# A change to a kernel

A Trainium2 kernel in raw Bass. Each change is traced through the code before it is run; then its result is given, and at the end why.

## The inputs

From the reference program:

~~~python
D_MODEL = 1024
BATCH = 1
SEQ = 512
DEPTH = 2
HEAD_DIM = 64
MLA_HEADS = 6
MLA_NOPE = 64
MLA_ROPE = 32
MLA_V = 64
MLA_QK = MLA_NOPE + MLA_ROPE
Q_LORA = 256
KV_LORA = 128
SWA_HEADS = 6
SWA_KV_HEADS = 2
SWA_GROUP = SWA_HEADS // SWA_KV_HEADS
WINDOW = 128
SB_HEADS = 4
BLOCK = 128
NUM_BUCKETS = 32
MAX_DISTANCE = 128
D_FF = 2816
ROPE_THETA = 10000.0
EPS = 1e-6
MLA_WIDTH = MLA_HEADS * MLA_V
SWA_WIDTH = SWA_HEADS * HEAD_DIM
SB_WIDTH = SB_HEADS * HEAD_DIM
D_MIX = MLA_WIDTH + SWA_WIDTH + SB_WIDTH
IN_SIZES = (Q_LORA, KV_LORA, MLA_ROPE,
            SWA_HEADS * HEAD_DIM, SWA_KV_HEADS * HEAD_DIM, SWA_KV_HEADS * HEAD_DIM,
            3 * SB_HEADS * HEAD_DIM)
D_IN = Q_LORA + KV_LORA + MLA_ROPE + (SWA_HEADS + 2 * SWA_KV_HEADS) * HEAD_DIM + 3 * SB_HEADS * HEAD_DIM
GRID_W = 64
CTX_LEN = 256
D_MIX_2 = D_MODEL
ATT_W = D_MIX_2 // 2
N_HEADS = ATT_W // HEAD_DIM
N_KV_HEADS = 2
GQA_GROUP = N_HEADS // N_KV_HEADS
KV_W = N_KV_HEADS * HEAD_DIM
CONV_K = 31
def setup_inputs(seed=0):
    out = dict(first_inputs(seed))
    for name, value in second_inputs(seed + 1).items():
        if name != "x":
            out[name + "_2"] = value
    return out
def setup_inputs(seed=0):
    import zlib
    import numpy as np
    out = dict(_drawn_inputs(seed))
    spreads = {}
    factors = {'q_a_norm': 5.783,
     'mla_q_norm': 6.277,
     'mla_k_norm': 6.503,
     'swa_q_norm': 5.161,
     'swa_k_norm': 5.638,
     'sinks': 8.0,
     'ctx_2': 4.221,
     'b_ada_2': 5.412,
     'norm_g_2': 8.0,
     'attn_sink_2': 8.0,
     'conv_b_2': 8.0,
     'conv_ln_g_2': 8.0,
     'conv_ln_b_2': 8.0,
     'b_four_2': 8.0,
     'final_g_2': 2.735}
    for name, (base, spread) in spreads.items():
        noise = np.random.default_rng([zlib.crc32(name.encode()), seed]).standard_normal(out[name].shape)
        drawn = base * np.exp(spread * noise) if base else spread * noise
        out[name] = __import__('jax').numpy.asarray(drawn.astype(out[name].dtype))
    for name, factor in factors.items():
        out[name] = (out[name] * factor).astype(out[name].dtype)
    return out
~~~

## The kernel

This version passes the check below. Parts that the changes do not touch are left out, as marked.

~~~python
import numpy as np
import concourse.bass as bass
import concourse.mybir as mybir
from concourse.alu_op_type import AluOpType as ALU
ACT = mybir.ActivationFunctionType
F32 = mybir.dt.float32
F32R = mybir.dt.float32r
I32 = mybir.dt.int32
AX = mybir.AxisListType.X
P = 128
D = 1024
KC = D // P
S = 512
NB = S // P
DEPTH = 2
EPS = 1e-6
D_FF = 2816
FC = D_FF // P
HD = 64
QL, KVL, ROPE = 256, 128, 32
QK = 96
# ... lines 22 to 25 left out
CTX = 256
NCB = CTX // P
B2_H, B2_G = 8, 4
CONV_K = 31
NEG = -1e30
MOD_W, MOD_ADA = 2 * 72, 2 * 24
FIRST_W, FIRST_ADA = 26, 4
FIRST_PE_W = 6
UP_W1 = 4
UP_W2, UP_ADA2 = 2, 2
LAYER_W = (UP_W1 + UP_W2) * (FC // 2)
# ... lines 37 to 51 left out
V2 = dict(ng=0, cw=8, cb=70, lg=72, lb=74, fb=76)
# ... lines 53 to 68 left out
class Queue:
    def __init__(self, prog, eng, name):
        self.prog, self.eng, self.done, self.seen = prog, eng, Counter(prog.nc, name), {}
        self.holder = prog.nc.alloc_semaphore(name + "_hold") if name == "sp_done" else None
    def need(self, *marks):
        for m in marks:
            if m is None:
                continue
            if isinstance(m, (list, tuple)):
                self.need(*m)
                continue
            c = m.counter
            old = self.seen.get(c)
            if old and old[1] == m.coef and old[0] >= m.const:
                continue
            if m.coef == 0 and m.const <= 0:
                continue
            self.seen[c] = (m.const, m.coef)
            self.eng.wait_ge(c.sem, m.const if m.coef == 0 else self.prog.reg * m.coef + m.const)
            if m.coef and self.holder:
                self.eng.sem_inc(self.holder, 1)
    def run(self, ins):
        ins.then_inc(self.done.sem, 1)
        self.done.const += 1
        return self.prog.mark(self.done)
    def load(self, counter, dst, src):
        self.eng.dma_start(dst, src).then_inc(counter.sem, 16)
# ... lines 96 to 100 left out
        self.pe = Queue(self, nc.tensor, "pe_done")
# ... lines 102 to 154 left out
def skewed(items, stages):
    for t in range(len(items) + len(stages) - 1):
        for s, stage in enumerate(stages):
            if 0 <= t - s < len(items):
                stage(items[t - s], t - s)
def build(nc, A, out):
    g = Prog(nc)
    pe, act, dve, sp = g.pe, g.act, g.dve, g.sp
    PE, SC, VE, GP = nc.tensor, nc.scalar, nc.vector, nc.gpsimd
    def exp_ln_tables():
        SC.preload_act_table_set("natural_log_exp_and_others")
    def silu_tables():
        SC.preload_act_table_set("silu_and_others")
# ... lines 168 to 170 left out
    def carve(base, size, items):
        made, off = [], 0
        for name, shape, dt in items:
            made.append(nc.alloc_sbuf_tensor_at(name, list(shape), dt, offset=base + off))
            off += (int(np.prod(shape[1:])) * 4 + 31) // 32 * 32
        assert off <= size, (items[0][0], off, size)
        return made
# ... lines 178 to 180 left out
    mods = sb("mods", [P, FIRST_W + DEPTH * LAYER_W])
# ... lines 182 to 184 left out
    vec2 = [sb(f"vec2_{l}", [P, V2_N]) for l in range(DEPTH)]
# ... lines 186 to 189 left out
    mod = [sb(f"mod{i}", [P, 24]) for i in range(4)]
    gain = [sb(f"gain{i}", [P, KC]) for i in range(4)]
# ... lines 192 to 194 left out
    sq = [sb(f"sq{i}", [P, S]) for i in range(2)]
    tmp = [sb(f"tmp{i}", [P, S]) for i in range(2)]
    rstd = [sb(f"rstd{i}", [P, S]) for i in range(2)]
    base = (nc.sbuf_base if isinstance(nc.sbuf_base, int) else nc.sbuf_base())
    base = (base + 63) // 64 * 64
    KB = 1024
    r_xs, r_stage, r_ring, r_misc = base, base + 32 * KB, base + 40 * KB, base + 72 * KB
    r_arena = base + 88 * KB
    T5_AT = 44 * KB
    arena_size = nc.sbuf_top - r_arena if isinstance(nc.sbuf_top, int) else nc.sbuf_usable_end - r_arena
    xh, xl = carve(r_xs, 32 * KB, [("xh", [P, KC, S], F32R), ("xl", [P, KC, S], F32R)])
    (stage,) = carve(r_stage, 8 * KB, [("stage", [P, 2, D], F32)])
    wh, wl = carve(r_ring, 32 * KB, [("wh", [P, 4, D], F32R), ("wl", [P, 4, D], F32R)])
    ah, al, mstage = carve(r_misc, 16 * KB, [("ah", [P, 2, S], F32R), ("al", [P, 2, S], F32R),
                                             ("mstage", [P, 2, D], F32)])
    (hid,) = carve(r_arena, arena_size, [("hid", [P, FC, S], F32)])
    (wuq, wukv, cq, kpe, _, va, qs, ks, vt, qc, kc, bias) = carve(r_arena, arena_size, [
# ... lines 212 to 214 left out
        ("bias", [P, NB, SWA_H, P], F32)])
    (otok,) = carve(r_arena, 16 * KB, [("otok", [P, NB, D], F32)])
    t5n, t5clamp, t5step, t5sum, posrow, relT, relD, poscol, poscolf = carve(r_arena + T5_AT, arena_size - T5_AT, [
        ("t5n", [P, NB, P], F32), ("t5_clamp", [P, S], F32), ("t5_step", [P, S], F32),
        ("t5_sum", [P, SWA_H, S], F32), ("t5_posrow", [P, S], I32), ("t5_table", [P, N_BUCKETS * SWA_H], F32),
        ("t5_delta", [P, N_BUCKETS * SWA_H], F32), ("t5_poscol", [P, NB], I32), ("t5_poscolf", [P, NB], F32)])
    FIRST_SLOTS = 8
    mfirst, afirst = carve(r_arena, T5_AT, [("mfirst", [P, FIRST_SLOTS, D], F32),
                                            ("afirst", [P, FIRST_W - FIRST_PE_W, P], F32)])
    qf, kf, pr = carve(r_xs, 32 * KB, [("qf", [P, MLA_H, S], F32), ("kf", [P, MLA_H, S], F32),
# ... lines 225 to 242 stand in the diff
    pr2, pt2, otc = carve(r_xs, 32 * KB, [("pr2", [P, 3, 640], F32), ("pt2", [P, 2, 640], F32),
                                          ("otc", [P, NCB, 512], F32)])
    ps = [nc.alloc_psum_tensor(f"ps{i}", [P, 512], F32) for i in range(8)]
    free = [None] * 8
    def C(name, n=P, p0=0, p1=P):
        return cst[p0:p1, CST[name]:CST[name] + n]
# ... lines 249 to 252 left out
    units = dict(n=0, stage_free=[None, None], ring_free=[None] * 4)
    def prep(src):
# ... lines 255 to 258 left out
        landed = sp.load(stage_in[s], stage[:, s, :], src)
# ... lines 260 to 266 left out
    def product(dst, r, xhs, xls, n=KC, chunks=None):
        for k in range(n):
# ... lines 269 to 273 left out
            last = PE.matmul(dst, b, xhs[:, k, :], start=False, stop=(k == n - 1))
        return last
    mod_state = dict(n=0, free=[None, None], acc=[None] * 8)
    def chunk_sums(tile, sums):
        last = {}
# ... lines 279 to 288 left out
    def first_mod_tile(src, t, col, on_pe):
# ... lines 290 to 292 left out
        if on_pe:
            pe.need(landed)
            for k in range(KC):
                ins = PE.matmul(ps[6][:, 3 * col:3 * col + 3], mfirst[:, s, k * P:(k + 1) * P],
# ... lines 297 to 314 left out
    def mod_columns(n, sums):
        pe.need(sums, free[6])
        for j in range(n):
            ins = PE.matmul(ps[6][:, j:j + 1], mod_acc(j), C("ones", 1), start=True, stop=True)
        m = pe.run(ins)
        for j in range(n):
            mod_state["acc"][j] = m
        return m
    def rms_rstd(ss_ap, width, out_ap, *need):
        act.need(*need)
        m = act.run(SC.activation(out_ap, ss_ap, ACT.Ln, bias=eps_col[0:ss_ap.shape[0], :], scale=1.0 / width))
        act.need(m)
        return m, act.run(SC.activation(out_ap, out_ap, ACT.Exp, scale=-0.5))
    eps_col = small[:, 95:96]
    norm_state = dict(sq=[None, None], tmp=[None, None], rs=[None, None], act_sq={})
    def square(k, src, n, x_ready):
        act.need(x_ready, norm_state["sq"][k % 2])
        norm_state["act_sq"][k] = act.run(SC.activation(sq[k % 2][:, 0:n], src[:, k, :], ACT.Square))
    def add_square(k, n, bank):
        if k == 0:
            pe.need(free[bank])
        pe.need(norm_state["act_sq"][k])
        m = pe.run(PE.matmul(ps[bank][:, 0:n], C("ones"), sq[k % 2][:, 0:n], start=(k == 0), stop=(k == KC - 1)))
        norm_state["sq"][k % 2] = norm_state["sum"] = m
    def sum_squares(src, n, bank, x_ready=None):
# ... lines 340 to 350 stand in the diff
        for k in range(KC + 1):
            if k < KC:
                dve.need(norm_state["tmp"][k % 2])
                scaled[k] = dve.run(VE.scalar_tensor_tensor(t_of(k), src[:, k, :], gn[:, k:k + 1], rs, ALU.mult,
                                                            ALU.mult))
                act.need(scaled[k])
                high[k] = act.run(SC.activation(H[:, k, :], t_of(k), ACT.Identity, bias=shift[:, k:k + 1]))
            if k:
                j = k - 1
                dve.need(high[j], scaled[j])
                l = dve.run(VE.scalar_tensor_tensor(L[:, j, :], t_of(j), shift[:, j:j + 1],
                                                    H[:, j, :].bitcast(F32), ALU.add, ALU.subtract))
                norm_state["tmp"][j % 2] = [high[j], l]
                chunks.append(l)
        norm_state["rs"][slot] = l
        return chunks
    def first_load(dst, src):
        return sp.load(misc_in, dst, src)
# ... lines 369 to 389 left out
    for t, (tile, col, pe_tile) in enumerate(first):
        marks[pe_tile] = first_mod_tile(A["wmod"][tile], t, col, pe_tile)
        if t == FIRST_SLOTS:
            x_in = sp.load(misc_in, x[:, :, :], A["xT"])
    pe.need(marks[False])
    for j in range(FIRST_W - FIRST_PE_W):
        ins = PE.matmul(ps[7][:, j:j + 1], afirst[:, j, :], C("ones", 1), start=True, stop=True)
# ... lines 397 to 403 left out
    for quarter, table in ((0.0, sin1), (np.pi / 2, cos1)):
        dve.need(ang_m, m)
        m = dve.run(VE.tensor_scalar(fold[:, :], ang[:, :], float(1 / (2 * np.pi)), float(quarter / (2 * np.pi)),
                                     ALU.mult, ALU.add))
# ... lines 408 to 412 left out
        m = dve.run(VE.scalar_tensor_tensor(fold[:, :], turns[:, :], -TWO_PI_PARTS[0], ang[:, :], ALU.mult, ALU.add))
        for part in TWO_PI_PARTS[1:]:
            dve.need(m)
            m = dve.run(VE.scalar_tensor_tensor(fold[:, :], turns[:, :], -part, fold[:, :], ALU.mult, ALU.add))
        dve.need(m)
        m = dve.run(VE.tensor_scalar(fold[:, :], fold[:, :], float(quarter), float(np.float32(3.1415925)),
                                     ALU.add, ALU.min))
        dve.need(m)
        m = dve.run(VE.tensor_scalar(fold[:, :], fold[:, :], float(np.float32(-3.1415925)), None, ALU.max))
        act.need(m)
        s = act.run(SC.activation(table[:, :], fold[:, :], ACT.Sin))
        dve.need(s)
        m = s
    dve.need(first_done)
    first = ps[6][:, 0:3 * (FIRST_PE_W + FIRST_ADA)].rearrange("p (t v) -> p t v", v=3)
    dve.run(VE.tensor_copy(mods[:, 0:FIRST_PE_W], first[:, 0:FIRST_PE_W, 0]))
    dve.run(VE.tensor_copy(mods_ada[:, 0:FIRST_ADA, :], first[:, FIRST_PE_W:, 1:3]))
    dve.run(VE.tensor_copy(mods[:, FIRST_PE_W:FIRST_W], ps[7][:, 0:FIRST_W - FIRST_PE_W]))
    gp_in = nc.alloc_semaphore("gp_in")
    gp_done = nc.alloc_semaphore("gp_done")
    bias_stored = nc.alloc_semaphore("bias_stored")
    scratch = nc.dram_tensor("bias_scratch", [SWA_H, P, NB * P], F32, kind="Internal").ap()
    gp = dict(n=0)
    def gp_run(ins):
        ins.then_inc(gp_done, 1)
        gp["n"] += 1
# ... lines 439 to 448 left out
    gp_run(GP.tensor_tensor(t5n[:, 1:NB, :], posf_row[:, 0:NB - 1, :], posf_row[:, 1:NB, :], ALU.subtract))
    gp_run(GP.affine_select(out=t5n[:, :, :], in_=t5n[:, :, :], compare_op=ALU.is_gt, fill=0.0, base=0,
                            pattern=[[0, NB], [1, P]], channel_multiplier=-1))
    gp_run(GP.tensor_tensor(t5n[:, :, :], t5n[:, :, :], posf_row, ALU.add))
    for b in range(NB):
        gp_run(GP.tensor_scalar(t5n[:, b, :], t5n[:, b, :], -1.0, poscolf[:, b:b + 1], ALU.mult, ALU.add))
    gp_run(GP.tensor_tensor(relD[:, SWA_H:], relT[:, SWA_H:], relT[:, :-SWA_H], ALU.subtract))
    n_row = t5n[:, :, :].rearrange("p b k -> p (b k)")
    for b, thr in enumerate(t5_thresholds(), start=1):
        gp_run(GP.tensor_scalar(t5clamp[:, :], n_row, float(thr), float(thr - 1), ALU.min, ALU.max))
        for h in range(SWA_H):
            d = b * SWA_H + h
            dst = t5sum[:, h, :] if b == 1 else t5step[:, :]
            gp_run(GP.tensor_scalar(dst, t5clamp[:, :], float(1 - thr), relD[:, d:d + 1], ALU.add, ALU.mult))
            if b > 1:
                gp_run(GP.tensor_tensor(t5sum[:, h, :], t5sum[:, h, :], t5step[:, :], ALU.add))
    for h in range(SWA_H):
        gp_run(GP.tensor_scalar(t5sum[:, h, :], t5sum[:, h, :], 1.0, relT[:, h:h + 1], ALU.mult, ALU.add))
        gp_run(GP.affine_select(out=t5sum[:, h, 0:P], in_=t5sum[:, h, 0:P], compare_op=ALU.is_ge, fill=NEG, base=0,
# ... lines 468 to 476 stand in the diff
        dve.need(need)
        m = dve.run(VE.tensor_tensor(dstL, src, bmod[:, bass.ds(bias0, n)], ALU.add))
        if half:
            dve.need(m)
            m = dve.run(VE.tensor_scalar(dstL, dstL, 0.5, None, ALU.mult))
        return m
    def make_mod(dstL, dstG, src, bias0, n, gains, need):
        m = mod_part(dstL[:, 0:n], n, src, bias0, need)
        dve.need(m)
        return dve.run(VE.scalar_tensor_tensor(dstG[:, :], dstL[:, 8:16], 1.0, gains, ALU.add, ALU.mult))
    def w_cols(tile, n):
        return mods[:, bass.ds(tile, n)]
    def ffn(unit_row, down_row, round_w, w0, ada0, gate, gate_tile, chunks, following, after_up):
        round_a = 4 - round_w
        silu_tables()
        st = dict(hidden=None)
        tbuf = list(norm_state["tmp"])
        mod_state["acc"] = [norm_state["sq"][j // 4] for j in range(8)]
        def up(i, last=False):
# ... lines 496 to 543 left out
        def split_hidden(k, j):
            src = hid[:, bass.ds(k, 1), :].rearrange("p a n -> p (a n)")
# ... lines 546 to 549 left out
        def down(k, j, first=False, last=False, nxt=None):
# ... lines 551 to 557 left out
            for m in range(KC):
# ... lines 559 to 561 left out
                ins = PE.matmul(ps[m][:, :], b, ah[:, j, :], start=False, stop=last, skip_group_check=True)
# ... lines 563 to 588 left out
    def turn(dst_ap, bank, src_of, n, need):
        pe.need(free[bank], *need)
        for c in range(n):
            ins = PE.transpose(ps[bank][:, c * P:(c + 1) * P], src_of(c), C("ident"))
        return pe.run(ins)
    def mixer1(l, gate, chunks, following):
# ... lines 595 to 606 left out
        n_in = len(IN1_COLS)
        sqf, rsf, tf = list(norm_state["sq"]), list(norm_state["rs"]), list(norm_state["tmp"])
        ssb = (6, 7)
        def in_a(t, _):
# ... lines 611 to 620 left out
        def in_b(t, _):
            bank, m, s = t % 4, T[t], t % 2
            psb = ps[bank]
            act.need(m)
            if t < 3:
                free[bank] = act.run(SC.activation(cq[:, t, :], psb[:, :], ACT.Copy))
            elif t == 3:
                free[bank] = act.run(SC.activation(kpe[HD:QK, :], psb[HD:QK, :], ACT.Copy))
            elif t < 8:
                act.need(sqf[s])
                T[t, "sq"] = act.run(SC.activation(sq[s][:, :], psb[:, :], ACT.Square))
            elif t in (8, 13, 14):
                act.need(tf[s])
                T[t, "v"] = act.run(SC.activation(tmp[s][:, :], psb[:, :], ACT.Copy))
                free[bank] = T[t, "v"]
            elif t < 11:
                free[bank] = act.run(SC.activation(qc[:, t - 9, :], psb[:, :], ACT.Copy, scale=HD ** -0.5))
            else:
                free[bank] = act.run(SC.activation(kc[:, t - 11, :], psb[:, :], ACT.Copy))
        def in_c(t, _):
            bank, s = t % 4, t % 2
            if 4 <= t < 8:
                b = ssb[s]
                pe.need(T[t, "sq"], free[b])
                m = pe.run(PE.matmul(ps[b][:, :], C("blk"), sq[s][:, :], start=True, stop=True))
                sqf[s] = m
                act.need(rsf[s])
                m1, rs = rms_rstd(ps[b][:, :], HD, rstd[s][:, :], m)
                free[b] = m1
                dst = qs[:, t - 4, :] if t < 7 else ks[:, :]
                gcol = qgain if t < 7 else vec1[:, V1["sk"]:V1["sk"] + 1]
                dve.need(rs, T[t], qg_m)
                m = dve.run(VE.scalar_tensor_tensor(dst, ps[bank][:, :], gcol, rstd[s][:, :], ALU.mult, ALU.mult))
                free[bank] = rsf[s] = m
            elif t in (8, 13, 14):
                b = 4 + s
                m = turn(None, b, lambda c: tmp[s][:, c * P:(c + 1) * P], NB, [T[t, "v"]])
                tf[s] = m
                col = {8: 0, 13: 128, 14: 256}[t]
                dve.need(m)
                free[b] = dve.run(VE.tensor_copy(vt[:, :, col:col + P],
                                                 ps[b][:, :].rearrange("p (b n) -> p b n", b=NB)))
        qgain, mqgain = small[:, 0:1], small[:, 1:2]
        dve.need(h_ready)
        dve.run(VE.tensor_scalar(qgain, vec1[:, V1["sq"]:V1["sq"] + 1], HD ** -0.5, None, ALU.mult))
# ... lines 666 to 673 left out
        for j, (c0, n, width, gcol) in enumerate(((0, 2, QL, "qa"), (2, 1, KVL, "kva"))):
# ... lines 675 to 680 left out
            m1, rs = rms_rstd(ps[b][:, :], width, rstd[j][:, :], m)
# ... lines 682 to 704 left out
        free[5], kr_ready = rotate(kr, ps[5], r_)
        items = [(kind, h) for h in range(MLA_H) for kind in ("q", "k")]
        W = {}
        def lat_a(it, n):
# ... lines 709 to 712 left out
            if kind == "q":
                for c in range(2):
                    ins = PE.matmul(ps[b][0:QK, :], wuq[:, c, h * QK:(h + 1) * QK], cq[:, c, :],
# ... lines 716 to 725 left out
        def lat_b(it, n):
# ... lines 727 to 732 left out
            m1, rs = rms_rstd(ps[b2][0:QK, :], QK, rstd[s][0:QK, :], m)
# ... lines 734 to 775 left out
        def at_a(it, n):
            kind, h, b = it
            bank = n % 4
            L = (b + 1) * P
# ... lines 780 to 786 left out
        def at_b(it, n):
            kind, h, b = it
            bank, L, s, c = n % 4, (b + 1) * P, n % 3, n % 16
# ... lines 790 to 829 left out
        def at_c(it, n):
            kind, h, b = it
            L, s, t = (b + 1) * P, n % 3, n % 2
# ... lines 833 to 841 left out
        def at_d(it, n):
# ... lines 843 to 846 left out
            for k in range(b + 1):
                v = va[:, k, h * HD:(h + 1) * HD] if kind == "mla" else vt[:, k, 128 + h * HD:128 + (h + 1) * HD]
                ins = PE.matmul(ps[bank][:, 0:HD], ptr_[:, t, k * P:(k + 1) * P], v, start=(k == 0), stop=(k == b))
# ... lines 850 to 867 left out
        def sw_a(it, n):
            kv, b = it
            r0 = kv * HD
            for which, kb in ((0, b), (1, b - 1)):
# ... lines 872 to 875 left out
                for j in range(SWA_G):
                    ins = PE.matmul(ps[bank][:, j * P:(j + 1) * P], qs[r0:r0 + HD, j, b * P:(b + 1) * P],
# ... lines 878 to 925 left out
        def sw_d(it, n):
# ... lines 927 to 930 left out
            for j in range(SWA_G):
                o = ps[bank][:, j * HD:(j + 1) * HD]
                PE_last = b == 0
                ins = PE.matmul(o, swl[t][:, j * P:(j + 1) * P], vt[:, b, kv * HD:(kv + 1) * HD], start=True, stop=PE_last)
                if b:
                    ins = PE.matmul(o, swu[t][:, j * P:(j + 1) * P], vt[:, b - 1, kv * HD:(kv + 1) * HD],
# ... lines 937 to 981 left out
        norm_state.update(sq=[None, None], rs=[None, None], tmp=[None, None])
        for t in range(KC):
# ... lines 984 to 988 left out
            m = pe.run(product(ps[bank][:, :], r, xh, xl))
            units["ring_free"][r] = m
            dve.need(m)
            upd = free[bank] = dve.run(VE.scalar_tensor_tensor(x[:, t, :], ps[bank][:, :], gate[:, t:t + 1], x[:, t, :],
                                                               ALU.mult, ALU.add))
# ... lines 994 to 997 left out
    def layer1(l):
        unit0, n_in = l * (2 * 2 * FC), len(IN1_COLS)
# ... lines 1000 to 1002 left out
        ready.append(prep(u1("gu", unit0)))
        ready.append(prep(u1("gu", unit0 + 1)))
        w_at = FIRST_W + l * LAYER_W
        b0 = l * 72
        vr = [make_mod(mod[0], gain[0], w_cols(b0, 16), b0, 16, vec1[:, 0:8], in_vec), None, None]
# ... lines 1008 to 1025 stand in the diff
        mod_state.update(n=0, free=[None, None], acc=[None] * 8)
        ready.clear()
        for i in range(8):
            free[i] = None
        norm_state.update(sq=[None, None], rs=[None, None], tmp=[None, None])
        g.barrier()
        g.end_layer()
    block2(nc, g, A, out, locals())
def block2(nc, g, A, out, env):
    pe, act, dve, sp = g.pe, g.act, g.dve, g.sp
    PE, SC, VE = nc.tensor, nc.scalar, nc.vector
# ... lines 1037 to 1042 stand in the diff
    (cn, sn, cnc, snc, w4, acc, accc, ot2, otc, ab, pr2, pt2) = (
        env[k] for k in "cn sn cnc snc w4 acc accc ot2 otc ab pr2 pt2".split())
    (sq, tmp, rstd, small, mod, gain, fin_g, misc_in, out_done, square, add_square) = (
        env[k] for k in "sq tmp rstd small mod gain fin_g misc_in out_done square add_square".split())
    mods_ada = env["mods_ada"]
    cos1, sin1, eps_col, norm_state = env["cos1"], env["sin1"], env["eps_col"], env["norm_state"]
    exp_ln_tables, silu_tables = env["exp_ln_tables"], env["silu_tables"]
    n_in = len(IN2_COLS)
    sp.load(misc_in, cos1[:, :], A["cos2"])
    sp.load(misc_in, sin1[:, :], A["sin2"])
    sp.load(misc_in, hctx[:, :, :], A["ctxT"])
    for l in range(DEPTH):
        sp.load(misc_in, env["vec2"][l][:, :], A["vec2"][l])
    first = sp.load(misc_in, env["sink2_row"][:, :],
# ... lines 1057 to 1063 left out
    for l in range(DEPTH):
        for v in range(2):
            mods_ready = make_mod(mod[2 * v + l], gain[2 * v + l], env["mods_ada"][:, 24 * l:24 * (l + 1), v],
                                  MOD_W + 24 * l, 24, env["vec2"][l][:, 0:8], None)
    dve.run(VE.tensor_scalar(env["sink2_neg"][:, :], env["sink2_row"][:, :], -1.0, None, ALU.mult))
    def layer2(l):
        with_ctx = l < DEPTH - 1
        vec2, modL, modC = env["vec2"][l], mod[l], mod[2 + l]
        sink2_row, sink2_neg = (env[k][:, l * B2_H:(l + 1) * B2_H] for k in ("sink2_row", "sink2_neg"))
        X = dict(n=S, nb=NB, H=xh, L=xl, q=q2, k=k2, v=v2, ga=ga, u=u2, gc=gc, fu=fu, gf=gf, acc=acc, ot=ot2,
# ... lines 1074 to 1085 stand in the diff
        def streams(t):
            return (0, 1) if with_ctx or t in (4, 5) else (0,)
        SZ = (X, Z)
        def run_product(t, z, chunks=None):
            bank, r = 2 * z + t % 2, T["unit", t]
            pe.need(free[bank])
            T[t, z] = pe.run(product(ps[bank][:, 0:SZ[z]["n"]], r, SZ[z]["H"], SZ[z]["L"], chunks=chunks))
            if z == streams(t)[-1]:
                units["ring_free"][r] = T[t, z]
        def in_a(t, _):
            nxt = A["win2"][l * n_in + t + 2] if t + 2 < n_in else A["wout2"][l * KC + t + 2 - n_in]
# ... lines 1097 to 1099 left out
            run_product(t, 0, None if t else hx_chunks)
        def in_z(t, _):
            if 1 in streams(t):
                pe.need(hc)
                run_product(t, 1)
        def in_b(t, z):
            if z in streams(t):
                st = SZ[z]
                n = st["n"]
                bank = 2 * z + t % 2
                src = ps[bank][:, 0:n]
                act.need(T[t, z])
                if t < 4 or t == 4:
                    dst = st["q"][:, t, :] if t < 4 else st["k"][:, :]
                    T[t, z, "e"] = free[bank] = act.run(
                        SC.activation(dst, src, ACT.Copy, scale=HD ** -0.5 if t < 4 else 1.0))
                elif t == 5:
                    b_ = tmp[z][:, 0:n]
                    act.need(bufs["tmp"][z])
                    T[t, z, "e"] = free[bank] = act.run(SC.activation(b_, src, ACT.Copy))
                elif t < 8:
                    T[t, z, "e"] = free[bank] = act.run(SC.activation(st["u"][:, t - 6, :], src, ACT.Copy, scale=0.5))
                elif t < 10:
                    act.need(bufs["sq"][z])
                    e = free[bank] = act.run(SC.activation(sq[z][:, 0:n], src, ACT.Tanh, scale=0.5))
                    dve.need(e, T[t - 2, z, "e"])
                    bufs["sq"][z] = dve.run(VE.scalar_tensor_tensor(st["u"][:, t - 8, :], sq[z][:, 0:n], 1.0,
                                                                    st["u"][:, t - 8, :], ALU.add, ALU.mult))
                elif t < 12:
                    free[bank] = act.run(SC.activation(st["gc"][:, t - 10, :], src, ACT.Silu))
                elif t < 14:
                    free[bank] = act.run(SC.activation(st["fu"][:, t - 12, :], src, ACT.Copy))
                elif t < 16:
                    free[bank] = act.run(SC.activation(st["gf"][:, t - 14, :], src, ACT.Silu))
                else:
                    free[bank] = act.run(SC.activation(st["ga"][:, t - 16, :], src, ACT.Silu))
        def in_c(t, _):
            if t <= 4:
                bank = 4 + t % 2
                dst = q2[:, t, :] if t < 4 else k2[:, :]
                pe.need(T[t, 0, "e"], free[bank])
                m = pe.run(PE.matmul(ps[bank][:, :], C("rot2"), dst, start=True, stop=True))
                dve.need(m, bufs["ctmp"][t % 2])
                a = free[bank] = dve.run(VE.tensor_tensor(rstd[t % 2][:, :], ps[bank][:, :], sin1[:, :], ALU.mult))
                b_ = dve.run(VE.tensor_tensor(dst, dst, cos1[:, :], ALU.mult))
                dve.need(a, b_)
                bufs["ctmp"][t % 2] = dve.run(VE.tensor_tensor(dst, dst, rstd[t % 2][:, :], ALU.add))
            elif t == 5:
                for z in streams(t):
                    st = SZ[z]
                    bank = 6 + z
                    m = turn(None, bank, lambda c: tmp[z][:, c * P:(c + 1) * P], st["nb"], [T[t, z, "e"]])
                    bufs["tmp"][z] = m
# ... lines 1153 to 1182 stand in the diff
            for b in range(nb):
                for c in range(2):
                    bank = (b * 2 + c) % 2
                    pe.need(free[bank])
                    m = pe.run(PE.matmul(ps[bank][:, 0:256], st["fu"][:, c, b * P:(b + 1) * P], C("cdsd", 256),
                                         start=True, stop=True))
                    act.need(m, st_ab[0] if zi else None)
                    free[bank] = abm = act.run(SC.activation(ab[:, b, c, :], ps[bank][:, 0:256], ACT.Copy))
            pe.need(abm, tabs)
            for c in range(2):
                bank = 2 + c
                pe.need(free[bank])
                for b in range(nb):
                    PE.matmul(ps[bank][:, 0:n], ab[:, b, c, 0:P], st["cn"][:, b, :], start=(b == 0), stop=False)
                    ins = PE.matmul(ps[bank][:, 0:n], ab[:, b, c, P:2 * P], st["sn"][:, b, :], start=False,
                                    stop=(b == nb - 1))
                m = pe.run(ins)
                act.need(m)
                f_m = free[bank] = act.run(SC.activation(st["fu"][:, c, :], ps[bank][:, 0:n], ACT.Copy))
            st_ab = [m]
            st["four"] = []
            for o in range(2):
                bank = 4 + o
                pe.need(free[bank], f_m)
                for c in range(2):
                    ins = PE.matmul(ps[bank][:, 0:n], w4[:, c, o * P:(o + 1) * P], st["fu"][:, c, :],
                                    start=(c == 0), stop=(c == 1))
                m = pe.run(ins)
                dve.need(m)
                y = st["gf"][:, o, :]
# ... lines 1213 to 1253 stand in the diff
        W, pbuf, ptbuf, smf = {}, [None] * 3, [None] * 2, [None] * 8
        def locs(z, b):
            return [] if z else [kb for kb in (b - 1, b, b + 1) if 0 <= kb < NB]
        def scol(slot, j):
            return small[:, 8 * slot + j:8 * slot + j + 1]
        def at_a(it, n):
# ... lines 1260 to 1262 left out
            lo = locs(z, b)
            bank = 2 * (n % 2)
            if lo:
                pe.need(free[bank])
                W[it, 0] = pe.run(PE.matmul(ps[bank][:, 0:len(lo) * P], q, k2[r0:r0 + HD, lo[0] * P:(lo[-1] + 1) * P],
                                            start=True, stop=True))
            pe.need(free[bank + 1])
            W[it, 1] = pe.run(PE.matmul(ps[bank + 1][:, 0:CTX], q, k2c[r0:r0 + HD, :], start=True, stop=True))
        def at_b(it, n):
            z, b, h = it
            lo, bank, s, c = locs(z, b), 2 * (n % 2), n % 3, n % 8
            nl = len(lo) * P
            L, K = ps[bank][:, 0:nl], ps[bank + 1][:, 0:CTX]
# ... lines 1276 to 1302 left out
        def at_c(it, n):
# ... lines 1304 to 1316 left out
            free[5] = act.run(SC.activation(pt2[:, t, nl * P:(nl + NCB) * P], ps[5][:, 0:CTX], ACT.Copy))
            W[it, "pt"].append(free[5])
        def at_d(it, n):
            z, b, h = it
            lo, t, c, bank = locs(z, b), n % 2, n % 8, 6 + n % 2
            r0 = (h // B2_G) * HD
            vals = [v2[:, kb, r0:r0 + HD] for kb in lo] + [v2c[:, cb, r0:r0 + HD] for cb in range(NCB)]
            pe.need(W[it, "pt"], free[bank])
            for i, v in enumerate(vals):
                ins = PE.matmul(ps[bank][:, 0:HD], pt2[:, t, i * P:(i + 1) * P], v, start=(i == 0),
                                stop=(i == len(vals) - 1))
            m = pe.run(ins)
            ptbuf[t] = m
# ... lines 1330 to 1337 stand in the diff
            pass
        for st in order:
            n, nb = st["n"], st["nb"]
            H, L = st["H"], st["L"]
            if st is X and with_ctx:
                g.barrier()
            tf = [None, None]
            for f in range(KC):
                if f < 4:
# ... lines 1347 to 1349 left out
                    m = free[bank] = dve.run(VE.tensor_tensor(tmp[s][:, 0:n], ps[bank][:, 0:n], st["ga"][:, f, :],
                                                              ALU.mult))
                    src = tmp[s][:, 0:n]
                else:
                    m = None
                    src = (st["gc"] if f < 6 else st["gf"])[:, f % 2, :]
                act.need(m)
                h = act.run(SC.activation(H[:, f, :], src, ACT.Copy))
# ... lines 1358 to 1363 left out
        norm_state.update(sq=[None, None], rs=[None, None], tmp=[list(tf), list(tf)])
        for t in range(KC):
            if t + 2 < KC:
                ready.append(prep(A["wout2"][l * KC + t + 2]))
            elif l + 1 < DEPTH:
                ready.append(prep(A["win2"][(l + 1) * n_in + t + 2 - KC]))
            r, split = ready.pop(0)
            for z, st in enumerate((X, Z) if with_ctx else (X,)):
# ... lines 1372 to 1374 left out
                m = pe.run(product(ps[bank][:, 0:n], r, st["H"], st["L"]))
                units["ring_free"][r] = m
                dve.need(m)
                free[bank] = dve.run(VE.scalar_tensor_tensor(st["res"][:, t, :], ps[bank][:, 0:n],
                                                             st["gate"][:, 16 + t:17 + t], st["res"][:, t, :],
                                                             ALU.mult, ALU.add))
                if st is X:
                    square(t, x, S, free[bank])
                    if t:
                        add_square(t - 1, S, 7)
# ... lines 1385 to 1391 stand in the diff
                                            ALU.mult, ALU.mult))
        sp.need(m)
        m = sp.load(out_done, out[:, k, :], x[:, k, :])
    sp.need(m)
def constants():
# ... lines 1397 to 1404 left out
    put("mean256", np.full((P, P), 1 / 256, f))
# ... lines 1406 to 1443 left out
    cnc, snc = dft(CTX)
    return dict(cst=c, upmask=up, cos2=np.cos(a2).astype(f), sin2=np.sin(a2).astype(f), cn=cn, sn=sn, cnc=cnc, snc=snc)
# ... lines 1446 to 1448 left out
    I = {k: np.asarray(v) for k, v in inputs.items()}
# ... lines 1450 to 1499 left out
~~~

## The check

Each version is built for the chip and then run in the instruction-level simulator with its race detector on. The run must end, and the outputs must be finite and agree with the reference within bounds. A version can fail by a data race, a semaphore race, a deadlock, NaN or inf, wrong values, a read of memory that it has not written, or a refusal by the build. The simulator fills memory that was never written with NaN and refuses most reads of bytes that still belong to an earlier tile.

## Change 1, to the kernel above

~~~diff
--- before.py
+++ after.py
@@ -225,18 +225,18 @@
                                        ("pr", [P, 3, S], F32)])
     ptr_, kpr, ones_wide = carve(r_misc, 16 * KB, [("pt", [P, 2, S], F32), ("kpr", [P, S], F32),
                                                    ("ones_wide", [P, S], F32)])
-    (hctx, ch, cl, q2, k2, v2, ga, u2, gc, fu, gf, k2c, v2c, u2c, gcc, fuc, gfc
+    (hctx, ch, cl, q2, k2, v2, ga, u2, gc, fu, gf, k2c, v2c, u2c, gcc, fuc, gfc, acc
      ) = carve(r_arena, arena_size, [
         ("hctx", [P, KC, CTX], F32), ("ch", [P, KC, CTX], F32R), ("cl", [P, KC, CTX], F32R),
         ("q2", [P, 4, S], F32), ("k2", [P, S], F32), ("v2", [P, NB, P], F32), ("ga", [P, 4, S], F32),
         ("u2", [P, 2, S], F32), ("gc", [P, 2, S], F32), ("fu", [P, 2, S], F32), ("gf", [P, 2, S], F32),
         ("k2c", [P, CTX], F32), ("v2c", [P, NCB, P], F32),
         ("u2c", [P, 2, CTX], F32), ("gcc", [P, 2, CTX], F32),
-        ("fuc", [P, 2, CTX], F32), ("gfc", [P, 2, CTX], F32)])
+        ("fuc", [P, 2, CTX], F32), ("gfc", [P, 2, CTX], F32), ("acc", [P, 2, S], F32)])
     cn, sn, ab = carve(r_xs, 32 * KB, [("cn", [P, NB, S], F32), ("sn", [P, NB, S], F32),
                                        ("ab", [P, NB, 2, 256], F32)])
-    acc, accc, cnc, snc, w4 = carve(r_arena + 8 * KB, 16 * KB, [
-        ("acc", [P, 2, S], F32), ("accc", [P, 2, CTX], F32), ("cnc", [P, NCB, CTX], F32),
+    accc, cnc, snc, w4 = carve(r_arena + 8 * KB, 16 * KB, [
+        ("accc", [P, 2, CTX], F32), ("cnc", [P, NCB, CTX], F32),
         ("snc", [P, NCB, CTX], F32), ("w4", [P, 2, 256], F32)])
     ot2, q2c, gac = carve(r_misc, 16 * KB, [("ot2", [P, NB, 512], F32), ("q2c", [P, 4, CTX], F32),
                                             ("gac", [P, 4, CTX], F32)])
@@ -340,11 +340,12 @@
         for k in range(KC):
             square(k, src, n, x_ready)
             add_square(k, n, bank)
-    def modulate(src, n, gn, shift, H, L, vec_ready, operands_free, bank=7, slot=0):
+    def norm_scale(n, bank, slot=0):
+        act.need(norm_state["rs"][slot])
+        free[bank], r = rms_rstd(ps[bank][:, 0:n], D, rstd[slot][:, 0:n], norm_state["sum"])
+        return r
+    def modulate(src, n, gn, shift, H, L, vec_ready, operands_free, r, slot=0):
         rs, t_of, chunks = rstd[slot][:, 0:n], lambda k: tmp[k % 2][:, 0:n], []
-        act.need(norm_state["rs"][slot])
-        m1, r = rms_rstd(ps[bank][:, 0:n], D, rs, norm_state["sum"])
-        free[bank] = m1
         scaled, high = {}, {}
         dve.need(r, vec_ready, operands_free)
         act.need(vec_ready, operands_free)
@@ -468,9 +469,15 @@
                                 pattern=[[-1, P]], channel_multiplier=1))
         GP.dma_start(scratch[h], t5sum[:, h, :]).then_inc(bias_stored, 16)
     GP.wait_ge(bias_stored, 16 * SWA_H)
+    exp_ln_tables()
+    act.need(m, x_in)
+    sum_squares(x, S, 7)
+    norm_scale(S, 7)
     g.barrier()
     sp.need(x_in)
     g.end_layer()
+    norm_state.update(sq=[None, None], rs=[None, None], tmp=[None, None])
+    free[6] = free[7] = None
     def u1(name, row):
         return A[name][bass.ds(row, 1)].rearrange("a p n -> (a p) n")
     def mod_part(dstL, n, src, bias0, need, half=False):
@@ -1008,18 +1015,17 @@
         def later_mods():
             vr[1] = make_mod(mod[1], gain[1], w_cols(b0 + 24, 24), b0 + 24, 24, vec1[:, 8:16], free[6])
             vr[2] = make_mod(mod[2], gain[2], w_cols(b0 + 48, 16), b0 + 48, 16, vec1[:, 16:24], free[6])
-        exp_ln_tables()
-        sum_squares(x, S, 7)
-        h = modulate(x, S, gain[0], mod[0], xh, xl, vr[0], None)
+        h = modulate(x, S, gain[0], mod[0], xh, xl, vr[0], None, None)
         ffn(unit0, l * 2 * FC, UP_W1, w_at, 0, mod[0][:, 16:24], b0 + 16, h,
             [u1("win1", l * n_in), u1("win1", l * n_in + 1)], later_mods)
-        h = modulate(x, S, gain[1], mod[1], xh, xl, vr[1], norm_state["sum"], bank=0)
+        h = modulate(x, S, gain[1], mod[1], xh, xl, vr[1], norm_state["sum"], norm_scale(S, 0))
         mixer1(l, mod[1][:, 16:24], h,
                [u1("wout1", l * KC), u1("wout1", l * KC + 1), u1("gu", unit0 + 2 * FC), u1("gu", unit0 + 2 * FC + 1)])
-        h = modulate(x, S, gain[2], mod[2], xh, xl, vr[2], norm_state["sum"])
+        h = modulate(x, S, gain[2], mod[2], xh, xl, vr[2], norm_state["sum"], norm_scale(S, 7))
         ffn(unit0 + 2 * FC, l * 2 * FC + FC, UP_W2, w_at + UP_W1 * (FC // 2),
             FIRST_ADA + l * (UP_ADA2 * (FC // 2)), mod[2][:, 16:24], b0 + 64, h,
             [u1("win2", 0), u1("win2", 1)], lambda: None)
+        norm_scale(S, 0)
     with nc.Fori(0, DEPTH, engines=g.engines) as l:
         layer1(l)
         units.update(n=0, stage_free=[None, None], ring_free=[None] * 4)
@@ -1037,6 +1043,7 @@
     (prep, product, ready, units, free, ps, C, u1, turn, make_mod, sum_squares, modulate, rms_rstd) = (
         env[k] for k in ("prep", "product", "ready", "units", "free", "ps", "C", "u1", "turn", "make_mod",
                          "sum_squares", "modulate", "rms_rstd"))
+    norm_scale = env["norm_scale"]
     (x, xh, xl, hctx, q2, k2, v2, ga, u2, gc, fu, gf, q2c, k2c, v2c, gac, u2c, gcc, fuc, gfc) = (
         env[k] for k in "x xh xl hctx q2 k2 v2 ga u2 gc fu gf q2c k2c v2c gac u2c gcc fuc gfc".split())
     ch, cl = env["ch"], env["cl"]
@@ -1074,12 +1081,12 @@
                  cn=cn, sn=sn, res=x, gate=modL)
         Z = dict(n=CTX, nb=NCB, H=ch, L=cl, q=q2c, k=k2c, v=v2c, ga=gac, u=u2c, gc=gcc, fu=fuc, gf=gfc, acc=accc,
                  ot=otc, cn=cnc, sn=snc, res=hctx, gate=modC)
-        if l == 0:
-            sum_squares(x, S, 7)
-        hx_chunks = modulate(x, S, gain[l], modL, xh, xl, mods_ready, norm_state["sum"])
+        hx_chunks = modulate(x, S, gain[l], modL, xh, xl, mods_ready, norm_state["sum"] if l else None,
+                             norm_scale(S, 7) if l else None)
         hx = hx_chunks[-1]
         sum_squares(hctx, CTX, 6)
-        hc = modulate(hctx, CTX, gain[2 + l], modC, ch, cl, mods_ready, norm_state["sum"], bank=6, slot=1)[-1]
+        hc = modulate(hctx, CTX, gain[2 + l], modC, ch, cl, mods_ready, norm_state["sum"],
+                      norm_scale(CTX, 6, slot=1), slot=1)[-1]
         silu_tables()
         T = {}
         bufs = dict(sq=list(norm_state["sq"]), tmp=list(norm_state["tmp"]), ctmp=list(norm_state["rs"]))
@@ -1153,30 +1160,71 @@
                     dve.need(m)
                     free[bank] = dve.run(VE.tensor_copy(st["v"][:, :, :],
                                                         ps[bank][:, 0:st["n"]].rearrange("p (b n) -> p b n", b=st["nb"])))
-        skewed(list(range(n_in)), [in_a, lambda t, _: (in_z(t, _), in_b(t, 0)), lambda t, _: (in_b(t, 1), in_c(t, _))])
+        act_streams = (X, Z) if with_ctx else (X,)
+        def conv_and_norm():
+            for zi, st in enumerate(act_streams):
+                n, u, ac = st["n"], st["u"], st["acc"]
+                last = [None, None]
+                for j, tap in enumerate([CONV_K // 2] + [t for t in range(CONV_K) if t != CONV_K // 2]):
+                    d = tap - CONV_K // 2
+                    lo, hi = max(0, -d), min(n, n - d)
+                    for c in range(2):
+                        w = vec2[:, V2["cw"] + c * CONV_K + tap:V2["cw"] + c * CONV_K + tap + 1]
+                        dve.need(last[c], st.get(("u", c)))
+                        if j == 0:
+                            last[c] = dve.run(VE.tensor_scalar(ac[:, c, :], u[:, c, :], w,
+                                                               vec2[:, V2["cb"] + c:V2["cb"] + c + 1], ALU.mult, ALU.add))
+                        else:
+                            last[c] = dve.run(VE.scalar_tensor_tensor(ac[:, c, lo:hi], u[:, c, lo + d:hi + d], w,
+                                                                      ac[:, c, lo:hi], ALU.mult, ALU.add))
+                        yield
+                yield "taps"
+                pe.need(last, free[6])
+                for c in range(2):
+                    ins = PE.matmul(ps[6][:, 0:n], C("mean256"), ac[:, c, :], start=(c == 0), stop=(c == 1))
+                m = pe.run(ins)
+                dve.need(m)
+                for c in range(2):
+                    cen = free[6] = dve.run(VE.tensor_tensor(ac[:, c, :], ac[:, c, :], ps[6][:, 0:n], ALU.subtract))
+                yield
+                act.need(cen, bufs["sq"])
+                for c in range(2):
+                    a = act.run(SC.activation(sq[c][:, 0:n], ac[:, c, :], ACT.Square))
+                pe.need(a, free[6])
+                for c in range(2):
+                    ins = PE.matmul(ps[6][:, 0:n], C("mean256"), sq[c][:, 0:n], start=(c == 0), stop=(c == 1))
+                m = pe.run(ins)
+                bufs["sq"] = [m, m]
+                act.need(bufs["ctmp"])
+                free[6], rs = rms_rstd(ps[6][:, 0:n], 1, rstd[zi][:, 0:n], m)
+                yield
+                dve.need(rs)
+                for c in range(2):
+                    st["ln", c] = dve.run(VE.scalar_tensor_tensor(ac[:, c, :], ac[:, c, :],
+                                                                  vec2[:, V2["lg"] + c:V2["lg"] + c + 1],
+                                                                  rstd[zi][:, 0:n], ALU.mult, ALU.mult))
+                yield
+        aside = conv_and_norm()
+        def beside(n):
+            for _ in range(n):
+                if next(aside, None) == "taps":
+                    return True
+        taps = dict(done=False)
+        def in_aside(t, _):
+            if t >= 9 and not taps["done"]:
+                taps["done"] = beside(6 if with_ctx else 5)
+        skewed(list(range(n_in)), [in_a, lambda t, _: (in_z(t, _), in_b(t, 0)),
+                                   lambda t, _: (in_b(t, 1), in_c(t, _), in_aside(t, _))])
         g.barrier()
         sp.load(misc_in, cn[:, :, :], A["cn"])
         sp.load(misc_in, sn[:, :, :], A["sn"])
         sp.load(misc_in, cnc[:, :, :], A["cnc"])
         sp.load(misc_in, snc[:, :, :], A["snc"])
         tabs = sp.load(misc_in, w4[:, :, :], A["w4"][l])
-        act_streams = (X, Z) if with_ctx else (X,)
-        for st in act_streams:
-            n, u, ac = st["n"], st["u"], st["acc"]
-            last = [None, None]
-            for j, tap in enumerate([CONV_K // 2] + [t for t in range(CONV_K) if t != CONV_K // 2]):
-                d = tap - CONV_K // 2
-                lo, hi = max(0, -d), min(n, n - d)
-                for c in range(2):
-                    w = vec2[:, V2["cw"] + c * CONV_K + tap:V2["cw"] + c * CONV_K + tap + 1]
-                    dve.need(last[c])
-                    if j == 0:
-                        last[c] = dve.run(VE.tensor_scalar(ac[:, c, :], u[:, c, :], w,
-                                                           vec2[:, V2["cb"] + c:V2["cb"] + c + 1], ALU.mult, ALU.add))
-                    else:
-                        last[c] = dve.run(VE.scalar_tensor_tensor(ac[:, c, lo:hi], u[:, c, lo + d:hi + d], w,
-                                                                  ac[:, c, lo:hi], ALU.mult, ALU.add))
-            st["conv"] = last
+        exp_ln_tables()
+        while not taps["done"]:
+            taps["done"] = beside(8)
+        beside(3)
         for zi, st in enumerate(act_streams):
             n, nb = st["n"], st["nb"]
             abm = None
@@ -1213,41 +1261,7 @@
                 free[bank] = dve.run(VE.scalar_tensor_tensor(y, ps[bank][:, 0:n],
                                                              vec2[:, V2["fb"] + o:V2["fb"] + o + 1], y,
                                                              ALU.add, ALU.mult))
-        exp_ln_tables()
-        sf = [None, None]
-        for st in act_streams:
-            n, ac = st["n"], st["acc"]
-            pe.need(st["conv"], free[6], free[7])
-            for c in range(2):
-                ins = PE.matmul(ps[6][:, 0:n], C("mean256"), ac[:, c, :], start=(c == 0), stop=(c == 1))
-            m = pe.run(ins)
-            dve.need(m)
-            for c in range(2):
-                cen = dve.run(VE.tensor_tensor(ac[:, c, :], ac[:, c, :], ps[6][:, 0:n], ALU.subtract))
-            free[6] = cen
-            for c in range(2):
-                act.need(cen, sf[c])
-                a = act.run(SC.activation(sq[c][:, 0:n], ac[:, c, :], ACT.Square))
-                pe.need(a)
-                m = sf[c] = pe.run(PE.matmul(ps[7][:, 0:n], C("mean256"), sq[c][:, 0:n], start=(c == 0), stop=(c == 1)))
-            zi = 0 if st is X else 1
-            m1, rs = rms_rstd(ps[7][:, 0:n], 1, rstd[zi][:, 0:n], m)
-            free[7] = m1
-            dve.need(rs)
-            for c in range(2):
-                st["ln", c] = dve.run(VE.scalar_tensor_tensor(ac[:, c, :], ac[:, c, :],
-                                                              vec2[:, V2["lg"] + c:V2["lg"] + c + 1],
-                                                              rstd[zi][:, 0:n], ALU.mult, ALU.mult))
-        silu_tables()
-        for st in act_streams:
-            for c in range(2):
-                act.need(st["ln", c])
-                a = act.run(SC.activation(st["acc"][:, c, :], st["acc"][:, c, :], ACT.Silu,
-                                          bias=vec2[:, V2["lb"] + c:V2["lb"] + c + 1]))
-                dve.need(a)
-                dve.run(VE.tensor_tensor(st["gc"][:, c, :], st["gc"][:, c, :], st["acc"][:, c, :], ALU.mult))
         g.barrier()
-        exp_ln_tables()
         items = [(0, b, h) for b in range(NB) for h in range(B2_H)]
         if with_ctx:
             items += [(1, b, h) for b in range(NCB) for h in range(B2_H)]
@@ -1330,8 +1344,20 @@
             dve.need(m, W[it, "r"])
             smf[c] = free[bank] = dve.run(VE.tensor_scalar(SZ[z]["ot"][:, b, h * HD:(h + 1) * HD], ps[bank][:, 0:HD],
                                                            scol(c, 7), None, ALU.mult))
-            act.need(None)
+            if n >= 4:
+                beside(3)
         skewed(items, [at_a, at_b, at_c, at_d])
+        for _ in aside:
+            pass
+        silu_tables()
+        for st in act_streams:
+            for c in range(2):
+                act.need(st["ln", c])
+                a = act.run(SC.activation(st["acc"][:, c, :], st["acc"][:, c, :], ACT.Silu,
+                                          bias=vec2[:, V2["lb"] + c:V2["lb"] + c + 1]))
+                dve.need(a)
+                dve.run(VE.tensor_tensor(st["gc"][:, c, :], st["gc"][:, c, :], st["acc"][:, c, :], ALU.mult))
+        exp_ln_tables()
         g.barrier()
         order = [Z, X] if with_ctx else [X]
         if with_ctx:
@@ -1385,7 +1411,7 @@
         add_square(KC - 1, S, 7)
     for l in range(DEPTH):
         layer2(l)
-    _, r = rms_rstd(ps[7][:, :], D, rstd[0][:, :], norm_state["sum"])
+    r = norm_scale(S, 7)
     dve.need(r)
     for k in range(KC):
         m = dve.run(VE.scalar_tensor_tensor(x[:, k, :], x[:, k, :], fin_g[:, k:k + 1], rstd[0][:, :],
~~~

### Trace

1. Hunks in order.
- H1: `acc` [P,2,S] leaves the carve over `ch`/`cl` and is appended to the arena list. `accc`, `cnc`, `snc`, `w4` shift down to `r_arena + 8 KB`.
- H2: `norm_scale(n, bank, slot)` is split out of `modulate`, which now takes the mark `r`.
- H3: before the first barrier come `exp_ln_tables`, `sum_squares(x, S, 7)` and `norm_scale(S, 7)` (`sq`, `ps[7]`, `rstd[0]`). Marks are reset after it.
- H4: `layer1` drops its opening `sum_squares` and ends with `norm_scale(S, 0)`.
- H5: `env["norm_scale"]`.
- H6: `layer2` uses `rstd[0]` as left by the loop when `l == 0`.
- H7: convolution and layer norm become the generator `conv_and_norm`, partly issued inside the input `skewed` loop (`u`, `acc`, `ps[6]`, `sq`, `rstd`).
- H8: the old layer-norm and Silu blocks are removed.
- H9: `beside(3)` in `at_d`; the Silu block moves after attention.
- H10: the final norm goes through `norm_scale`.

2. H1. `acc` adds 2·512·4 = 4 KiB. The list sums to 24+8+2+2+8+16+1+1+8+4 = 74 KiB. The arena begins 88 KiB past `base`, whose value is left out, so the total cannot be formed. The second carve uses 2+2+2+2 = 8 KiB and covers `ch` alone. `accc` aliases `ch`, so its first write must follow the input products; step 7 tests that.

3. H3. `first_done` is set in lines left out. `dve.run(VE.tensor_copy(mods[:, FIRST_PE_W:FIRST_W], ps[7][:, 0:20]))` reads `ps[7]`, and its mark is discarded. The new `add_square(0, S, 7)` writes `ps[7][:, 0:512]` after `pe.need(free[7])` and `pe.need(norm_state["act_sq"][0])`. No printed line sets `free[7]` before this point, but lines 397 to 403 are left out. The ACT chain is `act.need(m, x_in)`. The last printed assignment is `m = s`, the second `Sin`, which precedes the DVE copies in the dependency chain and says nothing about their completion. Is the matmul ordered after the copy out of `ps[7]`? By the printed lines it is not: PE waits on ACT, and ACT waits on its own `Sin` and on `x_in`. Lines 439 to 448 are left out. `free[7]` could not hold the copy's mark, since that line stores nothing. The Trainium skill's "PSUM — Partial Sum Buffer" states that two engines on one bank and quadrant at once collide and that banks must be guarded by semaphore. In the old code the barrier stood between the copy and the first `sum_squares`. This is a write-after-read on `ps[7]` with no printed order, and it is the first new access in the program.

4. H3, other buffers. `square` writes `sq[0..1]` and `norm_scale` writes `rstd[0]`. The definitions of `fold`, `ang` and `turns` are left out. `act.need(m, ...)` covers the last read of `fold`. `eps_col` is initialised in lines not printed. `x_in` is a mark on `misc_in` taken before later loads may share that counter; the old code also placed `sp.need(x_in)` here, and the counter logic is left out.

5. H4 and H6. Trip 0 reads `rstd[0]` from H3 across `g.barrier()`. Trip 1 and `layer2(0)` read it from `norm_scale(S, 0)`, followed by the barrier at the loop's end. Bank 0 matches the old `bank=0` after the first `ffn`. Whether the last `down` of the second `ffn` also sums squares into bank 0 lies in lines 563 to 588, left out; the function is the same one. Between the loop and `layer2(0)` the printed lines do not write `rstd`. `sum_squares(hctx, CTX, 6)` now runs with `norm_state["sq"]` reset, and the barrier orders it after earlier readers.

6. H7, first taps. `skewed` has three stages. At outer step 11 it runs `in_a(11)`, stage 1 of item 10, then stage 2 of item 9: `in_b(9, 1)`, `in_c(9)`, `in_aside(9)`. For X, `in_b(8, 0)` ran at step 9 and `in_b(9, 0)` at step 10. Each ends in
`bufs["sq"][z] = dve.run(VE.scalar_tensor_tensor(st["u"][:, t - 8, :], ...))`,
writing `u2[:, 0, :]` and `u2[:, 1, :]` on DVE. The first tap does `dve.need(last[c], st.get(("u", c)))`. With `last = [None, None]` only the second argument can wait. No line of the diff or of the printed `in_b` stores `st["u", c]`, so `get` returns None. Does another DVE wait on `dve_done` cover those writes? `in_c` waits on DVE marks only for `t <= 4`, all earlier. `dve.need(e, T[t - 2, z, "e"])` names ACT marks only. ACT's `act.need(bufs["sq"][z])` at t = 9, z = 0 waits on the DVE write of `u2[:, 0, :]`, and DVE then waits on that `e`, so chunk 0 is ordered through ACT. For chunk 1, the write comes at `in_b(9, 0)`. A later DVE wait, still before the first tap, is on `e` of `in_b(9, 1)`, whose ACT wait is `bufs["sq"][1]`, the write from `in_b(8, 1)`. At outer step 10, stage 1 (`in_b(9, 0)`) comes before stage 2 (`in_b(8, 1)`), so that mark is one count later on `dve_done` than the chunk 1 write, and `wait_ge` on it covers the write. With context, layer 0 is therefore closed through ACT.

7. Layer 1 has `with_ctx` false, so `streams(8)` and `streams(9)` are `(0,)`. The DVE sequence is: write `u2[:, 1, :]` (step 10), then at step 11 tap c = 0, then tap c = 1 reading `u2[:, 1, :]` with no wait. The Trainium skill's "VectorE: DVE Perf Modes" warns that a same-engine read-after-write needs a semaphore, though one intervening op removed the staleness in its measurement. No semaphore orders this pair, so it is a second unordered access. As for `accc`: `beside` returns at X's `"taps"`, and items 9 to 19 give 11 calls of 6 = 66 ≥ 63, so Z's taps start only in `at_d`, after two barriers. The alias with `ch` is closed.

8. After the barrier, `beside(3)` finishes X's norm on `ps[6]`, guarded by `pe.need(last, free[6])` and `pe.need(a, free[6])`. In attention, Z's norm shares `ps[6]` with `at_d`, and both sides read and set `free[6]`. Even if an `at_d` intervened between `free[6] = cen` and the second matmul, `pe.need(a, free[6])` would pick up its mark. `rstd[1]` and `sq` were last used before the barrier ahead of attention. `accc` is read by the Silu block before the barrier that precedes the rewriting of `ch`. The removed `free[7]` wait goes with the removed use of bank 7.

9. H10. `norm_state["rs"]` was reset at the output projection, and bank 7 is unchanged.

10. Ranking. The unguarded `ps[7]` write of step 3 is met first, subject to `m` not being reassigned in unprinted lines. The unguarded read of `u2[:, 1, :]` in layer 1 rests on printed lines and arises on every schedule. Both are accesses that no semaphore orders, so the forecast is a data race.

Verdict before the run: it fails with a data race (chance of passing: 17 in 100).

### Result

The version failed with a data race.

~~~text
PsumBankConflict: PSUM bank conflict (core 0): PE WRITE(ps7) and the earlier DVE READ(ps7) both use PSUM bank 7, partitions 0-31, and nothing orders them: the earlier instruction is DVE instruction #182 and engine PE is only synchronized with DVE instructions through #179.
Prior Instruction I-661 : DVE TensorCopy out=[dt.float32@mods_set+6:[[158, 128], [1, 20]]] in=[dt.float32@ps7_set:[[512, 128], [1, 20]]]  update:S[dve_done]++1
Current Instruction I-1530 :  PE Matmult wait:S[act_done]>=4 out=[dt.float32@ps7_set:[[512, 128], [1, 512]]] in=[dt.float32@sq0_set:[[512, 128], [1, 512]], dt.float32@cst_set+128:[[1889, 128], [1, 128]]] start_tensor_calc=True stop_tensor_calc=False tile_size=(128, 128) tile_position=(0, 0)  update:S[pe_done]++1
~~~

## Trying a fix

Step 3 found this: DVE #182 is the discarded-mark copy `ps[7]` to `mods`; PE's `add_square` matmul I-1530 knows DVE only through #179. `free[7]` must carry that copy's mark. Step 7's unstored `("u", c)` mark is the same slip and is mended too.

~~~diff
--- before.py
+++ after.py
@@ -429,5 +429,5 @@
     dve.run(VE.tensor_copy(mods[:, 0:FIRST_PE_W], first[:, 0:FIRST_PE_W, 0]))
     dve.run(VE.tensor_copy(mods_ada[:, 0:FIRST_ADA, :], first[:, FIRST_PE_W:, 1:3]))
-    dve.run(VE.tensor_copy(mods[:, FIRST_PE_W:FIRST_W], ps[7][:, 0:FIRST_W - FIRST_PE_W]))
+    free[7] = dve.run(VE.tensor_copy(mods[:, FIRST_PE_W:FIRST_W], ps[7][:, 0:FIRST_W - FIRST_PE_W]))
     gp_in = nc.alloc_semaphore("gp_in")
     gp_done = nc.alloc_semaphore("gp_done")
@@ -1131,5 +1131,5 @@
                     e = free[bank] = act.run(SC.activation(sq[z][:, 0:n], src, ACT.Tanh, scale=0.5))
                     dve.need(e, T[t - 2, z, "e"])
-                    bufs["sq"][z] = dve.run(VE.scalar_tensor_tensor(st["u"][:, t - 8, :], sq[z][:, 0:n], 1.0,
+                    bufs["sq"][z] = st["u", t - 8] = dve.run(VE.scalar_tensor_tensor(st["u"][:, t - 8, :], sq[z][:, 0:n], 1.0,
                                                                     st["u"][:, t - 8, :], ALU.add, ALU.mult))
                 elif t < 12:
~~~

`add_square(0, S, 7)` already needs `free[7]`, so PE now waits for DVE #182 before writing bank 7. The first taps now wait for the gated writes of `u2`. Both marks belong to instructions issued earlier, so no cycle arises, and no memory is added. The remaining risk is a hidden fault behind left-out lines, such as the initialisation of `eps_col` or the second `ffn`'s bank for its sum of squares. Chance of passing: 77 in 100.

The patched version passed the check.

The run confirms that `free[7]`, which `add_square` already needs, orders the reported pair. It cures the fault and gives up no part of the change: the first two squares on ACT still need not wait for the copy; each later one waits for the matmul that frees its `sq` buffer, and so for the copy. The `("u", c)` hunk was not tested alone. "The same slip" is false: that mark was kept in `bufs["sq"]`, not discarded. The `ps[6]` copies still discard theirs, which the barrier covers. The patched version was not run on a chip.

## Why change 1 failed

The deciding rule is the message's: two engines on one bank and quadrant must be ordered. The Trainium skill's "PSUM — Partial Sum Buffer" agrees. Before the change `g.barrier()` stood between the copy and the first `sum_squares`, and protected a copy whose mark was discarded.

A chip is exposed as well (not run). By that page, overlapping accesses raise a collision error and give wrong reads, and a late copy would put sums of squares into `mods`.

The trace's second fault, the read of `u2` without a wait, is not in the patched version; no run shows it failing.

The trace in hindsight. Step 3 decided it and named the reported pair. The message settles its doubt: no unprinted line orders PE after that copy.

Step 3's "the first new access in the program" is false: the `Square` into `sq[0]` precedes the matmul.

Step 10's "rests on printed lines" is false for `u2`. `in_a(11)` is issued between the write and the taps, and its body and `prep` are partly left out, so step 7's DVE sequence was a guess (not run).

The counts hold: 74 KiB, 8 KiB, and 66 ≥ 63 if `n_in` is 20, which is inferred from the four chunks of `ga` starting at t = 16, since `IN2_COLS` is not printed. Steps 2, 4 and 5 left space, `eps_col` and bank 0 to unprinted lines; the assert in `carve` cleared the space when both versions were built, and the patched version clears the other two in the simulator only.

To carry over. When work is hoisted above a barrier, list the earlier accesses by other engines to each PSUM bank it touches, and check that a wait orders each of them first: on its own mark, on a later mark of the same compute engine, or through another engine. A `dve.run(...)` whose result is discarded may have had only the barrier to order it.
